# A change to a kernel

A Trainium2 kernel in Tile. Each change is traced through the code before it is run; then its result is given, and at the end why.

## The inputs

From the reference program:

~~~python
D_MODEL = 2048
BATCH = 1
SEQ = 512
DEPTH = 1
CHUNK = 64
N_MIXERS = 2
EPS = 1e-6
SSM_EXPAND = 2
D_INNER = SSM_EXPAND * D_MODEL
SSM_HEADDIM = 64
SSM_HEADS = D_INNER // SSM_HEADDIM
SSM_GROUPS = 8
SSM_HEADS_PER_GROUP = SSM_HEADS // SSM_GROUPS
SSM_STATE = 128
SSM_CONV = 4
SSD_CHUNK = CHUNK
CONV_DIM = D_INNER + 2 * SSM_GROUPS * SSM_STATE
SSM_IN = D_INNER + CONV_DIM + SSM_HEADS
DT_MIN = 1e-3
DT_MAX = 1e-1
POOL_EXPAND = 2
D_POOL = POOL_EXPAND * D_MODEL
POOL_WINDOWS = (2, 4, 8, 16)
POOL_GROUPS = len(POOL_WINDOWS)
POOL_GROUP_DIM = D_POOL // POOL_GROUPS
kernel_name = "hybrid_ssd_multiscale_pool_trunk"
_drawn_inputs = setup_inputs
def setup_inputs(seed: int = 0) -> dict:
    key = jax.random.key(seed)
    ks = jax.random.split(key, 20)
    n_a = (DEPTH + N_MIXERS - 1) // N_MIXERS
    n_b = DEPTH // N_MIXERS
    f32 = jnp.float32
    x = jax.random.normal(ks[0], (BATCH, SEQ, D_MODEL), f32)
    ln_g = 1.0 + 0.05 * jax.random.normal(ks[1], (DEPTH, D_MODEL), f32)
    final_g = 1.0 + 0.05 * jax.random.normal(ks[2], (D_MODEL,), f32)
    ssm_w_in = jax.random.normal(ks[3], (n_a, D_MODEL, SSM_IN), f32) * D_MODEL ** -0.5
    ssm_conv_w = jax.random.normal(ks[4], (n_a, SSM_CONV, CONV_DIM), f32) * SSM_CONV ** -0.5
    ssm_conv_b = 0.01 * jax.random.normal(ks[5], (n_a, CONV_DIM), f32)
    u_dt = jax.random.uniform(ks[6], (n_a, SSM_HEADS), f32)
    dt0 = jnp.exp(u_dt * (np.log(DT_MAX) - np.log(DT_MIN)) + np.log(DT_MIN))
    ssm_dt_bias = dt0 + jnp.log(-jnp.expm1(-dt0))
    ssm_a_log = jnp.log(jax.random.uniform(ks[7], (n_a, SSM_HEADS), f32, 1.0, 16.0))
    ssm_d = 1.0 + 0.1 * jax.random.normal(ks[8], (n_a, SSM_HEADS), f32)
    ssm_norm_g = 1.0 + 0.05 * jax.random.normal(ks[9], (n_a, D_INNER), f32)
    ssm_w_out = jax.random.normal(ks[10], (n_a, D_INNER, D_MODEL), f32) * D_INNER ** -0.5
    pool_w_in = jax.random.normal(ks[11], (n_b, D_MODEL, 2 * D_POOL), f32) * D_MODEL ** -0.5
    pool_w_group = jax.random.normal(ks[12], (n_b, POOL_GROUPS, POOL_GROUP_DIM, POOL_GROUP_DIM), f32) * POOL_GROUP_DIM ** -0.5
    pool_scale = 1.0 + 0.1 * jax.random.normal(ks[13], (n_b, D_POOL), f32)
    pool_w_out = jax.random.normal(ks[14], (n_b, D_POOL, D_MODEL), f32) * D_POOL ** -0.5
    return {"x": x, "ln_g": ln_g, "final_g": final_g,
            "ssm_w_in": ssm_w_in, "ssm_conv_w": ssm_conv_w, "ssm_conv_b": ssm_conv_b,
            "ssm_dt_bias": ssm_dt_bias, "ssm_a_log": ssm_a_log, "ssm_d": ssm_d,
            "ssm_norm_g": ssm_norm_g, "ssm_w_out": ssm_w_out,
            "pool_w_in": pool_w_in, "pool_w_group": pool_w_group,
            "pool_scale": pool_scale, "pool_w_out": pool_w_out}
def setup_inputs(seed=0):
    import zlib
    import numpy as np
    out = dict(_drawn_inputs(seed))
    spreads = {}
    factors = {'ssm_conv_b': 5.767}
    for name, (base, spread) in spreads.items():
        noise = np.random.default_rng([zlib.crc32(name.encode()), seed]).standard_normal(out[name].shape)
        drawn = base * np.exp(spread * noise) if base else spread * noise
        out[name] = __import__('jax').numpy.asarray(drawn.astype(out[name].dtype))
    for name, factor in factors.items():
        out[name] = (out[name] * factor).astype(out[name].dtype)
    return out
~~~

## The kernel

This version passes the check below.

~~~python
from contextlib import ExitStack
import numpy as np
import concourse.bass as bass
import concourse.tile as tile
from concourse import mybir
from concourse._compat import with_exitstack
from concourse.masks import make_identity
F32 = mybir.dt.float32
F32R = mybir.dt.float32r
AF = mybir.ActivationFunctionType
ALU = mybir.AluOpType
MANUAL = {mybir.EngineType.PE, mybir.EngineType.SP, mybir.EngineType.Pool}
P = 128
L = 512
DM = 2048
KT = DM // P
DI = 4096
G = 8
H = 64
HD = 64
NC = L // P
UPG = 4
NU = G * UPG
EPS = 1e-6
KH = KT // 2
LH = L // 2
@with_exitstack
def mamba_layer(ctx: ExitStack, tc: tile.TileContext, d: dict, out: bass.AP):
    nc = tc.nc
    V, S, T, Q = nc.vector, nc.scalar, nc.tensor, nc.gpsimd
    sl = slice(None)
    ctx.enter_context(tc.manual_schedule(engines=MANUAL))
    urgent = tc.high_priority
    const = ctx.enter_context(tc.tile_pool(name="const", bufs=1))
    wp = ctx.enter_context(tc.tile_pool(name="wp", bufs=3))
    dram = ctx.enter_context(tc.tile_pool(name="dram", bufs=1, space=bass.MemoryType.DRAM))
    def psum(name, bufs):
        return tc.tile_pool(name=name, bufs=bufs, space=bass.MemoryType.PSUM)
    ps_mm = ctx.enter_context(psum("ps_mm", 2))
    ph1 = ExitStack()
    sp = ph1.enter_context(tc.tile_pool(name="ssd", bufs=1))
    edge = ctx.enter_context(tc.tile_pool(name="edge", bufs=1, side="right"))
    edge.tile([P, 8], F32, name="edge")
    phx = ExitStack()
    xp = phx.enter_context(tc.tile_pool(name="xhat", bufs=1, side="right"))
    ps_q = ph1.enter_context(psum("ps_q", 1))
    ps_s = ph1.enter_context(psum("ps_s", 2))
    ps_tr = ph1.enter_context(psum("ps_tr", 1))
    ps_yd = ph1.enter_context(psum("ps_yd", 1))
    ps_yo = ph1.enter_context(psum("ps_yo", 1))
    lng = const.tile([P, KT], F32, name="lng")
    S.dma_start(lng, d["lng"])
    one = const.tile([P, 1], F32, name="one")
    V.memset(one, 1.0)
    S.activation(one, one, AF.Identity)
    par = const.tile([P, 48 * 5 + 2 * NU], F32, name="par")
    convw = par[:, 0:192].rearrange("p (t k) -> p t k", k=4)
    convb = par[:, 192:240]
    dskip = par[:, 240:240 + NU]
    ng = par[:, 240 + NU:240 + 2 * NU]
    dab = const.tile([P, 2 * H], F32, name="dab")
    dtb, expa = dab[:, 0:H], dab[:, H:2 * H]
    RB = {"ra": 3, "rb": 1, "rc": 2}
    def load_piece(src, shape, name="ra"):
        raw = wp.tile(shape, F32, name=name, bufs=RB[name])
        nc.sync.dma_start(raw, src)
        return raw
    def split_piece(raw, shape, pool, names=("hi", "lo"), bufs=None):
        hi = pool.tile(shape, F32R, name=names[0], bufs=bufs)
        lo = pool.tile(shape, F32R, name=names[1], bufs=bufs)
        S.copy(out=hi, in_=raw)
        V.tensor_tensor(out=lo, in0=raw, in1=hi, op=ALU.subtract)
        return hi, lo
    def rsqrt_small(dst, ssq, pool, n, width, tag, bufs=1):
        v = pool.tile([P, width], F32, name=f"{tag}_v", bufs=bufs)
        V.tensor_scalar(out=v, in0=ssq, scalar1=1.0 / n, scalar2=EPS, op0=ALU.mult, op1=ALU.add)
        r = pool.tile([P, width], F32, name=f"{tag}_r", bufs=bufs)
        S.activation(r, v, AF.Sqrt)
        V.reciprocal(r, r)
        t = pool.tile([P, width], F32, name=f"{tag}_t", bufs=bufs)
        V.tensor_tensor(out=t, in0=r, in1=r, op=ALU.mult)
        V.tensor_tensor(out=t, in0=t, in1=v, op=ALU.mult)
        V.tensor_scalar(out=t, in0=t, scalar1=-0.5, scalar2=1.5, op0=ALU.mult, op1=ALU.add)
        V.tensor_tensor(out=dst, in0=r, in1=t, op=ALU.mult)
    yscr = [dram.tile([P, UPG, L], F32, name=f"yscr{g}") for g in range(G)]
    cscr = dram.tile([H, L], F32, name="cscr")
    escr = dram.tile([H, 2 * P], F32, name="escr")
    NPL = 8
    seq = [(("B", 0), ("C", 0))]
    for u in range(NU):
        if u % UPG == 2 and u + 2 < NU:
            seq.append((("B", u // UPG + 1), ("C", u // UPG + 1)))
        seq.append((("x", u), ("z", u)))
    plain = [s for pair in (seq[0], seq[1], seq[2], seq[3]) for s in pair]
    quads = [pair if pair[0][0] == "B" else pair[::-1] for pair in seq[NPL // 2:]]
    tile_of = {"z": 0, "x": 32, "B": 64, "C": 72}
    QS = 28
    at = {s: i * KT for i, s in enumerate(plain)}
    for i, pair in enumerate(quads):
        for s in pair:
            at[s] = NPL * KT + i * QS
    END = NPL * KT + len(quads) * QS
    WSH = [P, 8, P]
    OSH = [P, 2, L]
    def every(*pairs):
        return [(s, pairs) for s in range(4)]
    blocks = [[(0, (0,))] + every(0, 1)[1:] + [(0, (1, 2))] + every(2)[1:], (2, 3), every(3, 12), (4, 5),
              every(13), every(14, 15)]
    wo_order = [(p, s) for blk in blocks[:-1] if type(blk) is list for s, pairs in blk for p in pairs]
    def n_pieces(blk):
        return sum(len(pairs) for _, pairs in blk) if type(blk) is list else 0
    QSH = [P, 4, LH]
    base = [END]
    for i, blk in enumerate(blocks):
        late = 4 if i == 0 or type(blocks[i - 1]) is tuple else 0
        base.append(base[-1] + (4 * QS if type(blk) is tuple else 8 * n_pieces(blk) + late))
    def wo_src(p, s):
        return d["wo"][p // 2, s, :, p % 2 * 2:p % 2 * 2 + 2, :]
    pieces = {}
    opieces = {}
    rtag = ("ra", "ra", "rb", "rc")
    def w_half(s, half):
        kind, i = s
        return d["wi"][tile_of[kind] + i, :, half * 8:half * 8 + 8, :]
    def get_piece(n):
        if n < 2 * NPL and n not in pieces:
            pieces[n] = split_piece(load_piece(w_half(plain[n // 2], n % 2), WSH, rtag[n % 4]), WSH, wp)
    def get_out(n, name="ra"):
        if n < len(wo_order) and n not in opieces:
            opieces[n] = split_piece(load_piece(wo_src(*wo_order[n]), OSH, name), OSH,
                                     *((op, ("oh", "ol")) if n % 4 == 3 else (wp,)))
    xh = xp.tile([P, KT, L], F32R, name="xh")
    xl = xp.tile([P, KT, L], F32R, name="xl")
    SSH = [P, 4, LH]
    xr = sp.tile([P, L + 48], F32, name="xr")
    def load_x(k2):
        raw = xp.tile([P, 2, L], F32, name=f"s{k2}")
        n = 2 if k2 else 1
        for j in range(0, 2, n):
            nc.sync.dma_start(raw[:, j:j + n, :], d["xT"][:, 2 * k2 + j:2 * k2 + j + n, :])
        return raw
    def split_x(k2, raw):
        for j in range(2):
            k = 2 * k2 + j
            S.activation(xh[:, k, :], raw[:, j, :], AF.Identity, scale=lng[:, k:k + 1])
            V.scalar_tensor_tensor(out=xl[:, k, :], in0=raw[:, j, :], scalar=lng[:, k:k + 1],
                                   in1=xh[:, k, :].bitcast(F32), op0=ALU.mult, op1=ALU.subtract)
    sx = const.tile([P, L], F32, name="sx")
    ssq = const.tile([P, 2 * NC], F32, name="ssq")
    def square_x(i):
        raw = xp.tile([P, DM // 2], F32, name=f"s{8 + i % 4}")
        nc.sync.dma_start(raw, d["x"][i // 2 * P:(i // 2 + 1) * P, (i % 2) * (DM // 2):(i % 2 + 1) * (DM // 2)])
        S.activation(raw, raw, AF.Square, accum_out=ssq[:, i:i + 1])
    def mm_k(ps, w, k8, k):
        hi, lo = w
        for n, (a, b) in enumerate(((hi, xh), (hi, xl), (lo, xh))):
            for c in (slice(0, LH), slice(LH, L)):
                T.matmul(ps[:, c], a[:, k8, :], b[:, k, c], start=k == 0 and n == 0 and c.start == 0,
                         stop=k == KT - 1 and n == 2 and c.stop == L, skip_group_check=True)
    ps_bc = [ps_yo.tile([P, L], F32, name="yo"), ps_yd.tile([P, L], F32, name="yd")]
    w0, raws, xraw, dts = {}, {}, {}, {}
    def bc_raw(t, half):
        raws[t, half] = wp.tile(WSH, F32, name=rtag[2 * half + t], bufs=RB[rtag[2 * half + t]])
        names, bufs = (("h1h", "h1l"), 1) if t and half else (("hi", "lo"), None)
        w0[t, half] = [wp.tile(WSH, F32R, name=n, bufs=bufs) for n in names]
    def bc_load(t, half, c):
        nc.sync.dma_start(raws[t, half][:, c, :], w_half(plain[t], half)[:, c, :])
    def bc_split(t, half, c):
        raw, (hi, lo) = raws[t, half], w0[t, half]
        S.copy(out=hi[:, c, :], in_=raw[:, c, :])
        V.tensor_tensor(out=lo[:, c, :], in0=raw[:, c, :], in1=hi[:, c, :], op=ALU.subtract)
    q0, q1 = slice(0, 4), slice(4, 8)
    for t in range(2):
        bc_raw(t, 0)
    bc_load(0, 0, q0)
    xraw[0] = load_x(0)
    bc_load(1, 0, q0)
    xraw[1] = load_x(1)
    bc_load(0, 0, q1)
    bc_load(1, 0, q1)
    xraw[2] = load_x(2)
    for k in range(KT):
        if k == 0:
            bc_split(0, 0, q0)
            split_x(0, xraw[0])
            bc_split(1, 0, q0)
        elif k % 2 == 0:
            split_x(k // 2, xraw[k // 2])
        if k >= 8:
            square_x(k - 8)
        if k == 2:
            for t in range(2):
                bc_split(t, 0, q1)
            xraw[3] = load_x(3)
        if k == 4:
            for t in range(2):
                bc_raw(t, 1)
                bc_load(t, 1, sl)
                if t == 0:
                    xraw[4] = load_x(4)
            xraw[5] = load_x(5)
        if k == 6:
            for t in range(2):
                bc_split(t, 1, q0)
            xraw[6] = load_x(6)
            xraw[7] = load_x(7)
        if k == 8:
            for t in range(2):
                bc_split(t, 1, q1)
        if k == 10:
            nc.sync.dma_start(par, d["par"])
            get_piece(4)
            wd = xp.tile([P, KT, HD], F32, name="s0")
            nc.sync.dma_start(wd, d["wdt"])
            nc.sync.dma_start(dab, d["dab"].partition_broadcast(P))
        if k == 12:
            get_piece(5)
        for t in range(2):
            mm_k(ps_bc[t], w0[t, k // 8], k % 8, k)
    ident = const.tile([P, P], F32, name="ident")
    make_identity(nc, ident)
    mask = const.tile([P, 3, P], F32, name="mask")
    Q.memset(mask, 1.0)
    for i in (0, 1):
        Q.affine_select(out=mask[:, i, :], in_=mask[:, i, :], compare_op=ALU.is_ge, fill=0.0, base=0,
                        pattern=[[1, P]], channel_multiplier=-1)
    tri = mask[:, 0, :]
    ones = const.tile([P, P], F32, name="ones")
    Q.memset(ones, 1.0)
    Q.memset(xr[:, 0:3], 0.0)
    rtok = const.tile([P, NC], F32, name="rtok")
    rbc = const.tile([P, L], F32, name="rbc")
    def x_norm():
        st4 = const.tile([P, NC], F32, name="st4")
        V.tensor_tensor(out=st4, in0=ssq[:, 0::2], in1=ssq[:, 1::2], op=ALU.add)
        rsqrt_small(rtok, st4, const, DM, NC, "rx")
        diag = sp.tile([P, NC, P], F32, name="z", bufs=2)
        for c in range(NC):
            V.tensor_scalar(out=diag[:, c, :], in0=ident, scalar1=rtok[:, c:c + 1], scalar2=None, op0=ALU.mult)
        def rest():
            prb = ps_tr.tile([P, L], F32, name="tr")
            for c in range(NC):
                T.matmul(prb[:, c * P:(c + 1) * P], ones, diag[:, c, :], start=True, stop=True)
            V.tensor_copy(out=rbc, in_=prb)
        return rest
    dt = const.tile([P, NC, H], F32, name="dt")
    cs = const.tile([P, NC, H], F32, name="cs")
    nwl = const.tile([P, NC, H], F32, name="nwl")
    win = const.tile([P, 2, H], F32, name="win")
    dts["raw"] = wd
    def dt_load():
        wd = dts["raw"]
        wa = [sp.tile([P, KT // 2, P], F32R, name=n) for n in ("csb", "m")]
        for i in range(2):
            c = slice(i * 8, i * 8 + 8)
            S.copy(out=wa[i][:, :, 0:H], in_=wd[:, c, :])
            V.tensor_tensor(out=wa[i][:, :, H:P], in0=wd[:, c, :], in1=wa[i][:, :, 0:H], op=ALU.subtract)
        dts["w"] = wa
    def dt_mm():
        ps = ps_tr.tile([P, L], F32, name="tr")
        for k in range(KT):
            w = dts["w"][k // 8][:, k % 8, :]
            T.matmul(ps, w, xh[:, k, :], start=k == 0, stop=False)
            T.matmul(ps, w, xl[:, k, :], start=False, stop=k == KT - 1)
        dr = sp.tile([P, L], F32, name="sn")
        with urgent():
            V.tensor_tensor(out=dr, in0=ps, in1=rbc, op=ALU.mult)
        dts["r"] = dr
    def dt_softplus():
        pt = ps_tr.tile([P, NC, P], F32, name="tr")
        for c in range(NC):
            T.transpose(pt[:, c, :], dts["r"][:, c * P:(c + 1) * P], ident)
        t0 = sp.tile([P, NC, H], F32, name="z", bufs=2)
        t1 = sp.tile([P, NC, H], F32, name="bt", bufs=2)
        t2 = sp.tile([P, NC, H], F32, name="z", bufs=2)
        with urgent():
            V.tensor_tensor(out=t0, in0=pt[:, :, 0:H], in1=dtb.unsqueeze(1).to_broadcast([P, NC, H]), op=ALU.add)
            V.tensor_tensor(out=t0, in0=pt[:, :, H:P], in1=t0, op=ALU.add)
        V.scalar_tensor_tensor(out=t1, in0=t0, scalar=-1.0, in1=t0, op0=ALU.mult, op1=ALU.max)
        S.activation(t1, t1, AF.Exp, scale=-1.0)
        V.tensor_scalar(out=t2, in0=t1, scalar1=2.0, scalar2=None, op0=ALU.add)
        V.reciprocal(t2, t2)
        V.tensor_tensor(out=t1, in0=t1, in1=t2, op=ALU.mult)
        V.tensor_tensor(out=t2, in0=t1, in1=t1, op=ALU.mult)
        q = sp.tile([P, NC, H], F32, name="bt", bufs=2)
        V.tensor_scalar(out=q, in0=t2, scalar1=1.0 / 17, scalar2=None, op0=ALU.mult)
        for n in (15, 13, 11, 9, 7, 5, 3):
            V.scalar_tensor_tensor(out=q, in0=q, scalar=1.0 / n, in1=t2, op0=ALU.add, op1=ALU.mult)
        V.scalar_tensor_tensor(out=q, in0=q, scalar=1.0, in1=t1, op0=ALU.add, op1=ALU.mult)
        V.tensor_scalar(out=t0, in0=t0, scalar1=0.0, scalar2=None, op0=ALU.max)
        V.scalar_tensor_tensor(out=dt, in0=q, scalar=2.0, in1=t0, op0=ALU.mult, op1=ALU.add)
        S.activation(expa, expa, AF.Exp)
        V.scalar_tensor_tensor(out=t1, in0=dt, scalar=-1.0, in1=expa.unsqueeze(1).to_broadcast([P, NC, H]),
                               op0=ALU.mult, op1=ALU.mult)
        dts["a"] = t1
    def dt_cumul():
        pc = ps_tr.tile([P, NC, H], F32, name="tr")
        T.matmul(pc, tri, dts["a"], start=True, stop=True)
        with urgent():
            V.tensor_copy(out=cs, in_=pc)
    def dt_sums():
        pl = ps_tr.tile([P, NC, H], F32, name="tr")
        T.matmul(pl, ones, dts["a"], start=True, stop=True)
        with urgent():
            V.tensor_tensor(out=nwl, in0=pl, in1=cs, op=ALU.subtract)
            V.tensor_tensor(out=win[:, 0, :], in0=nwl[:, 0, :], in1=pl[:, 1, :], op=ALU.add)
        V.tensor_copy(out=win[:, 1, :], in_=nwl[:, 1, :])
        S.activation(win, win, AF.Exp)
    def dt_spread():
        pct = ps_tr.tile([H, NC, P], F32, name="tr")
        for c in range(NC):
            T.transpose(pct[:, c, :], cs[:, c, :], ident)
        cst = sp.tile([H, NC, P], F32, name="sn")
        with urgent():
            V.tensor_copy(out=cst, in_=pct)
        nc.sync.dma_start(cscr, cst.rearrange("h c l -> h (c l)"))
        ec = sp.tile([H, 2, P], F32, name="m")
        S.activation(ec[:, 0, :], cst[:, 2, :], AF.Exp)
        S.activation(ec[:, 1, :], cst[:, 3, :], AF.Exp, bias=cst[:, 2, P - 1:P])
        nc.sync.dma_start(escr, ec.rearrange("h c l -> h (c l)"))
    def conv_silu(t, name):
        ca = sp.tile([P, L], F32, name=name, bufs=2)
        V.tensor_scalar(out=ca, in0=xr[:, 3:L + 3], scalar1=convw[:, t, 3:4], scalar2=convb[:, t:t + 1],
                        op0=ALU.mult, op1=ALU.add)
        for k in range(3):
            V.scalar_tensor_tensor(out=ca, in0=xr[:, k:k + L], scalar=convw[:, t, k:k + 1], in1=ca,
                                   op0=ALU.mult, op1=ALU.add)
        with urgent():
            S.activation(ca, ca, AF.Silu)
        return ca
    def normed(ps):
        V.tensor_tensor(out=xr[:, 3:L + 3], in0=ps, in1=rbc, op=ALU.mult)
    def split(src, shape, name, bufs=1):
        hi = sp.tile(shape, F32R, name=name + "h", bufs=bufs)
        lo = sp.tile(shape, F32R, name=name + "l", bufs=bufs)
        S.copy(out=hi, in_=src)
        V.tensor_tensor(out=lo, in0=src, in1=hi, op=ALU.subtract)
        return hi, lo
    gr = [dict() for _ in range(G)]
    un = [dict() for _ in range(NU)]
    def g_b(g):
        gr[g]["B"] = conv_silu(32 + g, "bc")
    def g_bt(g):
        pbt = ps_tr.tile([P, 2, P], F32, name="tr")
        for c in range(2):
            T.transpose(pbt[:, c, :], gr[g]["B"][:, c * P:(c + 1) * P], ident)
        Bt = sp.tile([P, 2, P], F32, name="bt", bufs=2)
        with urgent():
            S.copy(out=Bt, in_=pbt)
        gr[g]["Bt"] = Bt
    def g_c(g):
        gr[g]["C"] = conv_silu(40 + g, "bc")
        gr[g]["Cs"] = split(gr[g]["C"][:, LH:L], [P, LH], "cst", 2)
    def g_cb(g, i):
        if i == 0:
            gr[g]["cbm"] = sp.tile([P, 2, 3, P], F32, name="cbm")
        B, C = gr[g]["B"], gr[g]["C"]
        pcb = (ps_yo if i else ps_yd).tile([P, 3, P], F32, name="yo" if i else "yd")
        s0 = slice(i * 2 * P, i * 2 * P + P)
        s1 = slice(i * 2 * P + P, (i + 1) * 2 * P)
        T.matmul(pcb[:, 0::2, :], B[:, s0], C[:, i * 2 * P:(i + 1) * 2 * P], start=True, stop=True)
        T.matmul(pcb[:, 1, :], B[:, s1], C[:, s1], start=True, stop=True)
        with urgent():
            V.tensor_tensor(out=gr[g]["cbm"][:, i], in0=pcb, in1=mask, op=ALU.mult)
    def u_load(u):
        csb = sp.tile([P, 2, L], F32, name="csb")
        nc.sync.dma_start(csb, cscr[2 * u:2 * u + 2, :].partition_broadcast(P))
        ecs = sp.tile([P, 2 * P], F32, name="ecs", bufs=3)
        for hh in range(2):
            nc.sync.dma_start(ecs[hh * HD:hh * HD + HD, :], escr[2 * u + hh, :].partition_broadcast(HD))
        un[u]["csb"], un[u]["ecs"] = csb, ecs
    def u_decay(u):
        csb, h0, cbm = un[u]["csb"], 2 * u, gr[u // UPG]["cbm"]
        m = sp.tile([P, 2, 6, P], F32, name="m")
        for i in range(2):
            for hh in range(2):
                h = h0 + hh
                la = csb[:, hh, i * 2 * P:i * 2 * P + P]
                lb = csb[:, hh, i * 2 * P + P:(i + 1) * 2 * P]
                S.activation(m[:, i, hh, :], la, AF.Relu, scale=-1.0, bias=cs[:, 2 * i, h:h + 1])
                S.activation(m[:, i, 2 + hh, :], lb, AF.Relu, scale=-1.0, bias=cs[:, 2 * i + 1, h:h + 1])
                S.activation(m[:, i, 4 + hh, :], lb, AF.Exp, bias=nwl[:, 2 * i, h:h + 1])
        S.activation(m[:, :, 0:4, :], m[:, :, 0:4, :], AF.Exp, scale=-1.0)
        m6 = m.rearrange("p c (b h) l -> p (c b) h l", h=2)
        V.tensor_tensor(out=m6, in0=m6, op=ALU.mult,
                        in1=cbm.rearrange("p c b l -> p (c b) l").unsqueeze(2).to_broadcast([P, 6, 2, P]))
        un[u]["m"] = m
    def u_x(u):
        un[u]["xs"] = conv_silu(u, "xs")
    def u_xt(u):
        xs, h0 = un[u]["xs"], 2 * u
        pt = ps_tr.tile([P, NC, 2, HD], F32, name="tr")
        for c in range(NC):
            T.transpose(pt[:, c], xs[:, c * P:(c + 1) * P], ident)
        xd = sp.tile([P, NC, 2, HD], F32, name="xd")
        with urgent():
            V.tensor_tensor(out=xd, in0=pt, in1=dt[:, :, h0:h0 + 2].unsqueeze(3).to_broadcast([P, NC, 2, HD]),
                            op=ALU.mult)
        xw = sp.tile([P, 2, 2, HD], F32, name="xw")
        V.tensor_tensor(out=xw, in0=xd[:, 0:2],
                        in1=win[:, :, h0:h0 + 2].unsqueeze(3).to_broadcast([P, 2, 2, HD]), op=ALU.mult)
        un[u]["xd"], un[u]["xw"] = xd, xw
    def u_state(u):
        pyo = ps_yo.tile([P, 3, P], F32, name="yo")
        Bt, xw = gr[u // UPG]["Bt"], un[u]["xw"]
        for c in range(2):
            T.matmul(pyo[:, 2, :], Bt[:, c, :], xw[:, c].rearrange("p h d -> p (h d)"), start=c == 0, stop=c == 1)
        if u == 0:
            sp.tile([P, 16], F32, name="gap")
        with urgent():
            un[u]["sts"] = split(pyo[:, 2, :], [P, P], "sts")
        un[u]["pyo"] = pyo
    def u_yd(u):
        pyd = ps_yd.tile([P, 2, 2 * P], F32, name="yd")
        xs, x, m = un[u]["xs"], un[u]["xd"], un[u]["m"]
        for i in range(2):
            for hh in range(2):
                r = slice(hh * HD, hh * HD + HD)
                T.matmul(pyd[r, i, :], x[:, 2 * i, hh, :], m[:, i, hh::4, :],
                         start=i == 0, stop=False, skip_group_check=True)
            for hh in range(2):
                r = slice(hh * HD, hh * HD + HD)
                T.matmul(pyd[r, i, P:2 * P], x[:, 2 * i + 1, hh, :], m[:, i, 2 + hh, :],
                         start=False, stop=i == 1, skip_group_check=True)
        y = xs
        V.scalar_tensor_tensor(out=y, in0=xs, scalar=dskip[:, u:u + 1], in1=pyd.rearrange("p c l -> p (c l)"),
                               op0=ALU.mult, op1=ALU.add)
        un[u]["y"], un[u]["pyd"] = y, pyd.rearrange("p c l -> p (c l)")
    def u_yo(u):
        y, ecs, z = un[u]["y"], un[u]["ecs"], un[u]["z"]
        pyo = un[u]["pyo"].rearrange("p b l -> p (b l)")[:, 0:2 * P]
        (ah, al), (bh, bl) = un[u]["sts"], gr[u // UPG]["Cs"]
        T.matmul(pyo, ah, bh, start=True, stop=False)
        T.matmul(pyo, ah, bl, start=False, stop=False)
        T.matmul(pyo, al, bh, start=False, stop=True)
        V.tensor_tensor(out=ecs, in0=pyo, in1=ecs, op=ALU.mult)
        V.tensor_tensor(out=y[:, 2 * P:L], in0=y[:, 2 * P:L], in1=ecs, op=ALU.add)
        V.tensor_tensor(out=z, in0=y, in1=z, op=ALU.mult)
        nc.sync.dma_start(yscr[u // UPG][:, u % UPG, :], z)
        if u == 0:
            S.activation(sx, z, AF.Square)
        else:
            y2 = un[u]["pyd"]
            S.activation(y2, z, AF.Square)
            V.tensor_tensor(out=sx, in0=sx, in1=y2, op=ALU.add)
    lo_, hi_ = slice(0, LH), slice(LH, L)
    form = {}
    def x_forms(g, j):
        k = 4 * g + 2 * j
        n1, n2 = [(sp if n in ("csb", "m") else wp).tile([P, 2, L], F32, name=n, bufs=1)
                  for n in (("csb", "m"), ("h1h", "h1l"))[j]]
        for n, k0 in ((n1, k), (n2, KH + k)):
            nc.sync.dma_start(n, d["xT"][:, k0:k0 + 2, :])
            for i in range(2):
                S.activation(n[:, i, :], n[:, i, :], AF.Identity, scale=lng[:, k0 + i:k0 + i + 1])
        if j == 0:
            for f, s in ((1, 0), (2, 4), (4, 8)):
                form[f, g] = [xp.tile(SSH, F32R, name=f"s{s + 2 * g + i}") for i in range(2)]
        jj = slice(2 * j, 2 * j + 2)
        t = wp.tile([P, 2, 2, LH], F32, name="rc", bufs=2)
        t1, t2 = t[:, 0], t[:, 1]
        def put(f, t):
            hi, lo = [x[:, jj, :] for x in form[f, g]]
            S.copy(out=hi, in_=t)
            V.tensor_tensor(out=lo, in0=t, in1=hi, op=ALU.subtract)
        V.tensor_tensor(out=t1, in0=n2[:, :, hi_], in1=n1[:, :, hi_], op=ALU.subtract)
        V.scalar_tensor_tensor(out=t2, in0=t1, scalar=-1.0, in1=n1[:, :, lo_], op0=ALU.mult, op1=ALU.subtract)
        put(1, t1)
        V.scalar_tensor_tensor(out=t1, in0=t2, scalar=-1.0, in1=n2[:, :, lo_], op0=ALU.mult, op1=ALU.subtract)
        put(2, t2)
        put(4, t1)
    def x_form3(j):
        kk = slice(2 * j, 2 * j + 2)
        h, lo = xh[:, kk, hi_], xl[:, kk, hi_]
        t = xr[:, 3:L + 3].rearrange("p (k l) -> p k l", k=2)
        V.tensor_tensor(out=t, in0=xh[:, kk, lo_], in1=h, op=ALU.subtract)
        V.tensor_tensor(out=t, in0=t, in1=xl[:, kk, lo_], op=ALU.add)
        V.tensor_tensor(out=t, in0=t, in1=lo, op=ALU.subtract)
        S.copy(out=h, in_=t)
        V.tensor_tensor(out=lo, in0=t, in1=h, op=ALU.subtract)
    def q_src(n, half, tile_):
        if n < len(quads):
            return w_half(quads[n][tile_], half), WSH
        i, s = divmod(n - len(quads), 4)
        return d["wq"][oquads[i][half], s, tile_], QSH
    def q_split(n, f, own=False):
        raw = qs[n][f]
        with urgent() if n >= len(quads) else ExitStack():
            qs[n, f] = split_piece(raw, WSH if n < len(quads) else QSH, wp, *((("h1h", "h1l"), 1) if own else ()))
    def q_load(n, f, half, tile_, name):
        qs.setdefault(n, {})[f] = load_piece(*q_src(n, half, tile_), name)
    def q_fetch(n, f, old, half, tile_):
        raw = qs[n][old]
        nc.gpsimd.dma_start(raw, q_src(n, half, tile_)[0], accum_op=ALU.add)
        qs[n][f] = raw
    def q_add(n, f, old, other):
        raw = qs[n][old]
        V.tensor_tensor(out=raw, in0=raw, in1=qs[n][other], op=ALU.add)
        qs[n][f] = raw
    qs = {}
    oquads = [blk for blk in blocks if type(blk) is tuple]
    def q_events(n, b, last, e=0, t1=0, lone=False):
        for o, f, a in ((-38 - e, q_load, ("R11", 0, 0, "ra")), (-23 - e, q_split, ("R11", True)),
                        (-23 - e, q_fetch, ("T1", "R11", 0, 1)), (-3 - e // 2 - t1, q_split, ("T1",)),
                        (-12 - e // 2, q_load, ("R22", 1, 1, "rc")), (1 - e // 2, q_add, ("T2", "T1", "R22")),
                        *(((5, q_split, ("R22",)), (9, q_split, ("T2",))) if lone else
                          ((5, q_split, ("T2",)), (9, q_split, ("R22",)))),
                        (-8, q_load, ("R21", 1, 0, "rc")), (12, q_add, ("T4", "T2", "R21")),
                        (13, q_split, ("R21",)),
                        (-7, q_load, ("R12", 0, 1, "rb")), (-7, q_fetch, ("T3", "R12", 1, 1)),
                        (17, q_split, ("T3",)), (23 if last else 29, q_split, ("T4",))):
            add(b + o, f, n, *a)
    def operand(f, k):
        if f in (1, 2, 4):
            return [x[:, k % 4, :] for x in form[f, k // 4]]
        k0, tt = {11: (0, lo_), 3: (0, hi_), 12: (KH, lo_), 22: (KH, hi_)}[f]
        return [x[:, k0 + k, tt] for x in (xh, xl)]
    def product(ps, w, f, first, step):
        for k in range(KH):
            if k % 2 == 0:
                run(step + k // 2)
            hi, lo = w()
            ah, al = operand(f, k)
            T.matmul(ps, hi[:, k, :], ah, start=first and k == 0, stop=False, skip_group_check=True)
            T.matmul(ps, hi[:, k, :], al, start=False, stop=False, skip_group_check=True)
            T.matmul(ps, lo[:, k, :], ah, start=False, stop=k == KH - 1, skip_group_check=True)
    def gate(u, ps, first=False):
        z = sp.tile([P, L], F32, name="z", bufs=2)
        with urgent() if first else ExitStack():
            V.tensor_tensor(out=z, in0=ps, in1=rbc, op=ALU.mult)
        S.activation(z, z, AF.Silu)
        un[u]["z"] = z
    def pair(n, prev):
        b = NPL * KT + n * QS
        (kp, ip), (kq, iq) = quads[n]
        s_, r_ = ps_s.tile([P, L], F32, name="S")[:, lo_], ps_q.tile([P, LH], F32, name="R")
        sn = sp.tile([P, 2, LH], F32, name="sn")
        zq = xr[:, 3:L + 3]
        W = lambda f: lambda: qs[n, f]
        A = ps_mm.tile([P, L], F32, name="mm")
        def first(step):
            product(s_, W("R11"), 11, True, step)
            with urgent():
                S.copy(out=A[:, lo_], in_=s_)
        def second(step):
            product(r_, W("T1"), 1, True, step)
            with urgent():
                S.copy(out=sn[:, 1, :], in_=r_)
        if prev:
            first(b)
            second(b + 4)
            prev(b + 8)
        else:
            second(b)
            first(b + 4)
            for i in range(8, 12):
                run(b + i)
        def third(step):
            product(r_, W("R22"), 4, False, step)
        def fourth(step):
            product(s_, W("T2"), 2, False, step)
            with urgent():
                S.copy(out=sn[:, 0, :], in_=s_)
        for f, step in zip((fourth, third) if prev else (third, fourth), (b + 12, b + 16)):
            f(step)
        with urgent():
            V.tensor_tensor(out=zq[:, lo_], in0=r_, in1=sn[:, 0, :], op=ALU.add)
        product(A[:, lo_], W("R21"), 12, False, b + 20)
        product(s_, W("T3"), 3, False, b + 24)
        with urgent():
            V.tensor_tensor(out=zq[:, hi_], in0=s_, in1=sn[:, 1, :], op=ALU.add)
            S.copy(out=A[:, hi_], in_=s_)
        V.scalar_tensor_tensor(out=zq, in0=zq, scalar=-1.0, in1=rbc, op0=ALU.mult, op1=ALU.mult)
        (g_c if kq == "C" else u_x)(iq)
        def last(step):
            product(A[:, hi_], W("T4"), 22, False, step)
            if kp == "B":
                with urgent():
                    normed(A)
                g_b(ip)
            else:
                gate(ip, A, True)
            qs.pop(n)
        return last
    ev = {}
    def add(step, f, *a):
        ev.setdefault(step, []).append((f, a))
    for g in range(1, G):
        for i in range(2):
            add(at["x", 4 * g] + 34, g_cb, g, i)
        add(at["x", 4 * g] + 34, g_bt, g)
    steps = {0: [66, 71, 63, 75, 87, 92], 1: [56, 65, 50, 68, 86, 92], NU - 1: [36, 46, 44, 65, 65, 71]}
    for u in range(NU):
        w = steps.get(u, [42, 54, 44, 72, 72, 78])
        for f in (3, 4, 5, 0, 2, 1):
            add(at["x", u] + w[f], (u_load, u_decay, u_xt, u_state, u_yd, u_yo)[f], u)
    for n in range(len(quads)):
        q_events(n, NPL * KT + n * QS, n == len(quads) - 1, 0 if n else 14, lone=not n)
    for i in range(4):
        add(49 + 7 * i, x_forms, i // 2, i % 2)
        add(114 + 4 * i, x_form3, i)
    def run(step):
        for f, a in ev.pop(step, ()):
            f(*a)
    def finish(n, ps):
        kind, i = plain[n]
        if kind == "z":
            gate(i, ps)
        else:
            normed(ps)
            {"B": g_b, "C": g_c, "x": u_x}[kind](i)
    def split_y(yr, k, h, lo):
        S.activation(h, yr, AF.Identity, scale=ng[:, k:k + 1])
        V.scalar_tensor_tensor(out=lo, in0=yr, scalar=ng[:, k:k + 1], in1=h.bitcast(F32), op0=ALU.mult,
                               op1=ALU.subtract)
    YB = {0: "h1", 1: "ya", 2: "yb", 3: "ya", 12: "yb", 13: "ya", 14: "yb", 15: "yc"}
    def load_y(p):
        n = YB[p]
        pool = wp if n == "h1" else op if n == "ya" else fp
        early = p in (0, 2)
        yr = (wp if early else op).tile([P, 2, L], F32, name="ra" if early else "yr", bufs=RB["ra"] if early else 2)
        nc.sync.dma_start(yr, yscr[p // 2][:, p % 2 * 2:p % 2 * 2 + 2, :])
        h, lo = [pool.tile([P, 2, L], F32R, name=n + c, bufs=1) for c in "hl"]
        for j in range(2):
            split_y(yr[:, j, :], 2 * p + j, h[:, j, :], lo[:, j, :])
        ys[p] = h, lo
    ys = {}
    add(END - QS + 8, load_y, 0)
    add(END - 9, get_out, 0, "rc")
    add(END - 4, get_out, 1, "rb")
    b0 = 2 * KT
    st = {}
    def norm_a():
        with urgent():
            st["rest"] = x_norm()
    def norm_b():
        with urgent():
            st["rest"]()
        finish(0, ps_bc[0])
        finish(1, ps_bc[1])
        finish(2, st["x0"])
    add(b0 + 3, dt_load)
    add(b0 + 10, norm_a)
    add(b0 + 16, norm_b)
    add(b0 + 18, dt_mm)
    add(b0 + 44, g_bt, 0)
    add(b0 + 26, dt_softplus)
    add(b0 + 37, g_cb, 0, 0)
    add(b0 + 37, g_cb, 0, 1)
    add(b0 + 59, dt_cumul)
    add(b0 + 62, dt_sums)
    add(b0 + 64, dt_spread)
    for n in range(2, NPL):
        ps = None
        for k in range(KT):
            if k % 8 == 0:
                get_piece(2 * n + k // 8 + 2)
            run(n * KT + k)
            if ps is None:
                ps = (ps_mm.tile([P, L], F32, name="mm") if n % 2 == 0 else
                      ps_s.tile([P, L], F32, name="S"))
            mm_k(ps, pieces[2 * n + k // 8], k % 8, k)
            if k % 8 == 7:
                del pieces[2 * n + k // 8]
        if n == 2:
            st["x0"] = ps
        else:
            finish(n, ps)
    prev = None
    for n in range(len(quads)):
        prev = pair(n, prev)
    step = END
    yform = {}
    yraw = {}
    def y_fetch(i, j):
        yraw[i, j] = n1, n2 = [op.tile([P, 2, L], F32, name="yr", bufs=2) for _ in range(2)]
        for n, g in zip((n1, n2), oquads[i]):
            nc.sync.dma_start(n, yscr[g][:, 2 * j:2 * j + 2, :])
            for k in range(2):
                kk = 4 * g + 2 * j + k
                S.activation(n[:, k, :], n[:, k, :], AF.Identity, scale=ng[:, kk:kk + 1])
    def y_forms(i, j):
        n1, n2 = yraw.pop((i, j))
        if j == 0:
            if i == 0:
                op.tile([P, 16], F32, name="gap")
            for f in YF:
                yform[i, f] = [op.tile(QSH, F32R, name=f"f{f}{c}") for c in "hl"]
            if i == 0:
                op.tile([P, 32], F32, name="gap1")
        jj = slice(2 * j, 2 * j + 2)
        t = fp.tile([P, 2, 2, LH], F32, name="yt")
        t1, t2 = t[:, 0], t[:, 1]
        def put(f, t):
            hi, lo = [x[:, jj, :] for x in yform[i, f]]
            S.copy(out=hi, in_=t)
            V.tensor_tensor(out=lo, in0=t, in1=hi, op=ALU.subtract)
        put(11, n1[:, :, lo_])
        V.tensor_tensor(out=t1, in0=n2[:, :, hi_], in1=n1[:, :, hi_], op=ALU.subtract)
        put(1, t1)
        V.scalar_tensor_tensor(out=t2, in0=t1, scalar=-1.0, in1=n1[:, :, lo_], op0=ALU.mult, op1=ALU.subtract)
        V.tensor_tensor(out=n1[:, :, hi_], in0=n1[:, :, lo_], in1=n1[:, :, hi_], op=ALU.subtract)
        V.scalar_tensor_tensor(out=t1, in0=t2, scalar=-1.0, in1=n2[:, :, lo_], op0=ALU.mult, op1=ALU.subtract)
        put(4, t1)
        put(2, t2)
        put(12, n2[:, :, lo_])
        put(3, n1[:, :, hi_])
        put(22, n2[:, :, hi_])
    YF = (11, 1, 4, 2, 12, 3, 22)
    def oproduct(ps, i, w, f, first, step):
        yh, yl = yform[i, f]
        for t in range(2):
            tt = slice(t * P, (t + 1) * P)
            for k in range(4):
                if k % 2 == 0:
                    run(step + 2 * t + k // 2)
                hi, lo = w()
                st, en = first and t == 0 and k == 0, k == 3
                T.matmul(ps[:, t, :], yh[:, k, tt], hi[:, k, :], start=st, stop=False, skip_group_check=True)
                T.matmul(ps[:, t, :], yl[:, k, tt], hi[:, k, :], start=False, stop=False, skip_group_check=True)
                T.matmul(ps[:, t, :], yh[:, k, tt], lo[:, k, :], start=False, stop=en, skip_group_check=True)
    def opair(i, s, b, prev):
        n = len(quads) + 4 * i + s
        s_, r_ = [ps_o.tile([P, 2, LH], F32, name="mm") for _ in range(2)]
        W = lambda f: lambda: qs[n, f]
        c = [slice(s * L + h * LH, s * L + h * LH + LH) for h in range(2)]
        p0, p1 = acc[:, 0:2, c[0]], acc[:, 2:4, c[0]]
        q0, q1 = acc[:, 0:2, c[1]], acc[:, 2:4, c[1]]
        A0 = ps_mm.tile([P, 2, LH], F32, name="mm")
        def first(step):
            oproduct(s_, i, W("R11"), 11, True, step)
            with urgent():
                S.copy(out=A0, in_=s_)
        def second(step):
            oproduct(r_, i, W("T1"), 1, True, step)
            with urgent():
                V.tensor_tensor(out=q1, in0=q1, in1=r_, op=ALU.subtract)
        if prev:
            first(b)
            second(b + 4)
            prev(b + 8)
        else:
            second(b)
            first(b + 4)
            for k in range(8, 12):
                run(b + k)
        def third(step):
            oproduct(r_, i, W("R22"), 4, False, step)
            V.tensor_tensor(out=q0, in0=q0, in1=r_, op=ALU.subtract)
        def fourth(step):
            oproduct(s_, i, W("T2"), 2, False, step)
            with urgent():
                V.tensor_tensor(out=q0, in0=q0, in1=s_, op=ALU.subtract)
        for f, at_ in zip((fourth, third) if prev else (third, fourth), (b + 12, b + 16)):
            f(at_)
        oproduct(A0, i, W("R21"), 12, False, b + 20)
        V.tensor_tensor(out=p0, in0=p0, in1=A0, op=ALU.add)
        oproduct(s_, i, W("T3"), 3, False, b + 24)
        A1 = ps_mm.tile([P, 2, LH], F32, name="mm")
        with urgent():
            S.copy(out=A1, in_=s_)
        V.tensor_tensor(out=q1, in0=q1, in1=s_, op=ALU.subtract)
        def last(step):
            oproduct(A1, i, W("T4"), 22, False, step)
            V.tensor_tensor(out=p1, in0=p1, in1=A1, op=ALU.add)
            qs.pop(n)
        return last
    def mm_o(ps, w, y, t, first, last):
        tt = slice(t * P, (t + 1) * P)
        for k in range(2):
            hi, lo, yh, yl = w[0][:, k, :], w[1][:, k, :], y[0][:, k, tt], y[1][:, k, tt]
            T.matmul(ps, yh, hi, start=first and k == 0, stop=False)
            T.matmul(ps, yh, lo, start=False, stop=False)
            T.matmul(ps, yl, hi, start=False, stop=last and k == 1)
    def y_norm():
        pssq = ps_tr.tile([P, L], F32, name="tr")
        for c in range(NC):
            T.matmul(pssq[:, c:c + 1], sx[:, c * P:(c + 1) * P], ones[:, 0:1], start=True, stop=True)
        rsqrt_small(ry, pssq[:, 0:NC], const, DI, NC, "ry")
        V.tensor_scalar(out=rms, in0=pssq[:, 0:NC], scalar1=1.0 / DI, scalar2=EPS, op0=ALU.mult, op1=ALU.add)
        V.tensor_tensor(out=rms, in0=rms, in1=ry, op=ALU.mult)
    ry = const.tile([P, NC], F32, name="ry")
    rms = const.tile([P, NC], F32, name="rms")
    add(max(ev) + 8, y_norm)
    wlast = []
    def residual(t, s):
        xt = fp.tile([P, L], F32, name="xt", bufs=2)
        nc.sync.dma_start(xt, d["x"][t * P:(t + 1) * P, s * L:(s + 1) * L])
        a = acc[:, t, s * L:(s + 1) * L]
        V.scalar_tensor_tensor(out=a, in0=xt, scalar=rms[:, t:t + 1], in1=a, op0=ALU.mult, op1=ALU.add)
    def last_piece(i):
        raw = load_piece(wo_src(14 + i % 2, i // 2), OSH)
        hi, lo = [op.tile(OSH, F32R, name=f"f{YF[i]}{c}" if i < 7 else "o" + c) for c in "hl"]
        S.copy(out=hi, in_=raw)
        V.tensor_tensor(out=lo, in0=raw, in1=hi, op=ALU.subtract)
        wlast.append((hi, lo))
    m = 0
    for i, blk in enumerate(blocks):
        if type(blk) is tuple:
            for s in range(4):
                q_events(len(quads) + 4 * m + s, base[i] + s * QS, s == 3, 0, 3 if s == 0 else 0, s == 0)
            for j in range(2):
                add(base[i] - ((50, 32), (54, 32))[m][j], y_fetch, m, j)
                add(base[i] - ((39, 24), (47, 24))[m][j], y_forms, m, j)
            m += 1
    sb = [i for i, blk in enumerate(blocks) if type(blk) is tuple]
    for i in range(16):
        add(base[sb[0]] + 4 + 16 * i, residual, i % 4, i // 4)
    for st, p in ((base[1] + 80, 3), (base[1] + 90, 12), (base[3] + 60, 13),
                  (base[3] + 80, 14), (base[4] + 8, 15)):
        add(st, load_y, p)
    for i in range(7):
        add(base[4] - QS + 5 + 5 * i, last_piece, i)
    for i in sb:
        n0 = sum(n_pieces(b) for b in blocks[:i])
        add(base[i + 1] - 9, get_out, n0, "rc")
        add(base[i + 1] - 4, get_out, n0 + 1, "rb")
    first = [ps_s.tile([P, L], F32, name="S"), ps_mm.tile([P, L], F32, name="mm")]
    for t in range(2):
        for k in range(2):
            run(step)
            step += 1
        mm_o(first[t], opieces[0], ys[0], t, True, True)
    prev(step)
    prev = None
    step += 4
    phx.close()
    op = ctx.enter_context(tc.tile_pool(name="op", bufs=1, side="right"))
    acc = op.tile([P, NC, DM], F32, name="acc")
    ps_o = None
    fp = None
    n0 = 0
    m = 0
    for kb, blk in enumerate(blocks[:-1]):
        if type(blk) is tuple:
            assert step == base[kb], (step, base[kb])
            for s in range(4):
                prev = opair(m, s, step, prev)
                step += QS
            m += 1
            continue
        end = n0 + n_pieces(blk) + (n_pieces(blocks[kb + 1]) if kb + 2 < len(blocks) else 0)
        for s, pairs in blk:
            ps = [None] * NC
            for p in pairs:
                for n in range(n0 + 1, min(n0 + 4, end)):
                    get_out(n)
                if kb == 0 and n0 == 0:
                    load_y(1)
                for t in range(NC):
                    if p == pairs[0]:
                        ps[t] = first.pop(0) if first else (ps_o or (ps_s, ps_mm)[t % 2]).tile(
                            [P, L], F32, name="mm" if ps_o or t % 2 else "S")
                    if kb or n0 or t > 1:
                        for k in range(2):
                            run(step)
                            step += 1
                        mm_o(ps[t], opieces[n0], ys[p], t, p == pairs[0], p == pairs[-1])
                    if p == pairs[-1]:
                        a = acc[:, t, s * L:(s + 1) * L]
                        with urgent():
                            if kb == 0 and 0 in pairs:
                                S.copy(out=a, in_=ps[t])
                            else:
                                V.tensor_tensor(out=a, in0=ps[t], in1=a, op=ALU.add)
                    if prev and t > 0:
                        prev(step)
                        step += 4
                        prev = None
                del opieces[n0]
                n0 += 1
                if n0 == 7:
                    ph1.close()
                    ps_o = ctx.enter_context(psum("ps_o", 6))
                    fp = ctx.enter_context(tc.tile_pool(name="fp", bufs=1))
                    load_y(2)
                    fg = fp.tile([P, DM], F32, name="fg")
                    nc.sync.dma_start(fg, d["fg"].partition_broadcast(P))
    assert not ev, ev
    last_piece(7)
    for t in range(NC):
        ss = fp.tile([P, 4], F32, name="ss", bufs=2)
        for s in range(4):
            ps = ps_o.tile([P, L], F32, name="mm")
            for i in range(2):
                mm_o(ps, wlast[2 * s + i], ys[14 + i], t, i == 0, i == 1)
            a = acc[:, t, s * L:(s + 1) * L]
            V.tensor_tensor(out=a, in0=ps, in1=a, op=ALU.add)
            sq = fp.tile([P, L], F32, name="sq", bufs=2)
            S.activation(sq, a, AF.Square, scale=ry[:, t:t + 1], accum_out=ss[:, s:s + 1])
            V.tensor_tensor(out=acc[:, max(t - 1, 0), s * L:(s + 1) * L], in0=a, in1=fg[:, s * L:(s + 1) * L],
                            op=ALU.mult)
        xg = acc[:, max(t - 1, 0), :]
        s1 = fp.tile([P, 1], F32, name="s1", bufs=2)
        V.tensor_reduce(out=s1, in_=ss, axis=mybir.AxisListType.X, op=ALU.add)
        ro = fp.tile([P, 1], F32, name="ro", bufs=2)
        rsqrt_small(ro, s1, fp, DM, 1, "ro", 2)
        V.tensor_tensor(out=ro, in0=ro, in1=ry[:, t:t + 1], op=ALU.mult)
        n = 2 if t < NC - 1 else 4
        for i in range(n):
            c = slice(i * (DM // n), (i + 1) * (DM // n))
            if i < n - 1:
                V.tensor_scalar(out=xg[:, c], in0=xg[:, c], scalar1=ro, scalar2=None, op0=ALU.mult)
            else:
                S.activation(xg[:, c], xg[:, c], AF.Identity, scale=ro)
            (nc.sync, nc.scalar)[i // (n - 1)].dma_start(out[t * P:(t + 1) * P, c], xg[:, c])
def layout(x, ln_g, final_g, w_in, conv_w, conv_b, dt_bias, a_log, dsk, norm_g, w_out):
    c = np.ascontiguousarray
    w = w_in[0]
    return {
        "x": c(x[0]),
        "xT": c(x[0].T.reshape(KT, P, L).transpose(1, 0, 2)),
        "lng": c(ln_g[0].reshape(KT, P).T),
        "fg": c(final_g),
        "wi": c(w[:, :10240].reshape(KT, P, 80, P).transpose(2, 1, 0, 3)),
        "wdt": c(w[:, 10240:].reshape(KT, P, H).transpose(1, 0, 2)),
        "par": c(np.concatenate([conv_w[0].reshape(4, 48, P).transpose(2, 1, 0).reshape(P, 192),
                                 conv_b[0].reshape(48, P).T, np.repeat(dsk[0], HD).reshape(NU, P).T,
                                 norm_g[0].reshape(NU, P).T], axis=1)),
        "dab": c(np.concatenate([dt_bias[0], a_log[0]])),
        "wq": c(w_out[0].reshape(G, 4, P, 4, 2, L // 2).transpose(0, 3, 4, 2, 1, 5)),
        "wo": c(w_out[0].reshape(G, 4, P, 4, L).transpose(0, 3, 2, 1, 4)),
    }
def kernel(x, ln_g, final_g, ssm_w_in, ssm_conv_w, ssm_conv_b, ssm_dt_bias, ssm_a_log, ssm_d,
           ssm_norm_g, ssm_w_out, **unused):
    import concourse.bacc as bacc
    from concourse.bass_utils import run_bass_kernel_spmd
    arrays = layout(*[np.asarray(a) for a in (x, ln_g, final_g, ssm_w_in, ssm_conv_w, ssm_conv_b,
                                              ssm_dt_bias, ssm_a_log, ssm_d, ssm_norm_g, ssm_w_out)])
    nc = bacc.Bacc("TRN2", target_bir_lowering=False, num_devices=1, dynamic_dma_scratch_size=1024)
    d = {n: nc.dram_tensor(f"in_{n}", a.shape, mybir.dt.from_np(a.dtype), kind="ExternalInput").ap()
         for n, a in arrays.items()}
    out = nc.dram_tensor("out", (L, DM), F32, kind="ExternalOutput").ap()
    with tile.TileContext(nc) as tc:
        mamba_layer(tc, d, out)
    r = run_bass_kernel_spmd(nc, [{f"in_{n}": a for n, a in arrays.items()}], core_ids=[0])
    return r.results[0]["out"].reshape(1, L, DM)
~~~

## The check

Each version is built for the chip and then run in the instruction-level simulator with its race detector on. The run must end, and the outputs must be finite and agree with the reference within bounds. A version can fail by a data race, a semaphore race, a deadlock, NaN or inf, wrong values, a read of memory that it has not written, or a refusal by the build. The simulator fills memory that was never written with NaN and refuses most reads of bytes that still belong to an earlier tile. Tile gives a tile its slot at its first write; tiles of one tag take their slots in the order in which the code first writes them, while other ready work may be reordered; a deadlock over slots is found when the kernel is built.

## Change 1, to the kernel above

~~~diff
--- before.py
+++ after.py
@@ -124,7 +124,9 @@
         return d["wi"][tile_of[kind] + i, :, half * 8:half * 8 + 8, :]
     def get_piece(n):
         if n < 2 * NPL and n not in pieces:
-            pieces[n] = split_piece(load_piece(w_half(plain[n // 2], n % 2), WSH, rtag[n % 4]), WSH, wp)
+            raw = load_piece(w_half(plain[n // 2], n % 2), WSH, rtag[n % 4])
+            with urgent():
+                pieces[n] = split_piece(raw, WSH, wp)
     def get_out(n, name="ra"):
         if n < len(wo_order) and n not in opieces:
             opieces[n] = split_piece(load_piece(wo_src(*wo_order[n]), OSH, name), OSH,
@@ -535,7 +537,7 @@
         (kp, ip), (kq, iq) = quads[n]
         s_, r_ = ps_s.tile([P, L], F32, name="S")[:, lo_], ps_q.tile([P, LH], F32, name="R")
         sn = sp.tile([P, 2, LH], F32, name="sn")
-        zq = xr[:, 3:L + 3]
+        zq = sn.rearrange("p h l -> p (h l)") if n == 0 else xr[:, 3:L + 3]
         W = lambda f: lambda: qs[n, f]
         A = ps_mm.tile([P, L], F32, name="mm")
         def first(step):
@@ -570,7 +572,7 @@
         with urgent():
             V.tensor_tensor(out=zq[:, hi_], in0=s_, in1=sn[:, 1, :], op=ALU.add)
             S.copy(out=A[:, hi_], in_=s_)
-        V.scalar_tensor_tensor(out=zq, in0=zq, scalar=-1.0, in1=rbc, op0=ALU.mult, op1=ALU.mult)
+        V.scalar_tensor_tensor(out=xr[:, 3:L + 3], in0=zq, scalar=-1.0, in1=rbc, op0=ALU.mult, op1=ALU.mult)
         (g_c if kq == "C" else u_x)(iq)
         def last(step):
             product(A[:, hi_], W("T4"), 22, False, step)
@@ -589,9 +591,9 @@
         for i in range(2):
             add(at["x", 4 * g] + 34, g_cb, g, i)
         add(at["x", 4 * g] + 34, g_bt, g)
-    steps = {0: [66, 71, 63, 75, 87, 92], 1: [56, 65, 50, 68, 86, 92], NU - 1: [36, 46, 44, 65, 65, 71]}
+    steps = {0: [66, 71, 63, 104, 104, 114], 1: [56, 76, 72, 108, 108, 114], NU - 1: [36, 46, 44, 65, 65, 71]}
     for u in range(NU):
-        w = steps.get(u, [42, 54, 44, 72, 72, 78])
+        w = steps.get(u, [12 if u > 2 and u % UPG == 2 else 42, 54, 44, 72, 72, 78])
         for f in (3, 4, 5, 0, 2, 1):
             add(at["x", u] + w[f], (u_load, u_decay, u_xt, u_state, u_yd, u_yo)[f], u)
     for n in range(len(quads)):
@@ -627,7 +629,7 @@
     ys = {}
     add(END - QS + 8, load_y, 0)
     add(END - 9, get_out, 0, "rc")
-    add(END - 4, get_out, 1, "rb")
+    add(END - 7, get_out, 1, "rb")
     b0 = 2 * KT
     st = {}
     def norm_a():
~~~

### Trace

1. The diff, hunk by hunk.
- `get_piece`: the same load; the `split_piece` now sits under `urgent()`. Touches wp tags `ra/rb/rc`, `hi`, `lo`.
- `pair`: for `n == 0`, `zq` is a flat view of `sn` (SBUF, `[P, 512]`) instead of `xr[:, 3:L+3]`.
- `pair`: the final scale now always writes `xr[:, 3:L+3]`, reading `zq`.
- `steps`: units 0 and 1 get new steps for `u_decay`, `u_xt`, `u_state`, `u_yd`, `u_yo`. Touches `xd`, `xw`, `m`, `sts`, `yo`, `yd`.
- default `w`: `u_load` moves from 42 to 12 for `u > 2 and u % UPG == 2`. Touches `csb` (1 slot), `ecs` (3 slots), and the SP queue.
- `get_out` 1 moves from `END - 4` to `END - 7`. Touches `rb`, `hi`, `lo`.

2. `get_piece`. Does the priority alter data? ACT and DVE are not in `MANUAL`, so only their ready work is reordered. The raw tile still comes from `load_piece`, and the splits read it through a tracked dependence. The tag order hi, lo is unchanged. Closed.

3. `zq` as a view of `sn` in pair 0. `V.tensor_tensor(out=zq[:, lo_], in0=r_, in1=sn[:, 0, :])` overwrites `sn[:, 0, :]` element for element with the same address pattern, and `zq[:, hi_]` does likewise with `sn[:, 1, :]`. The halves are disjoint: the first write covers elements 0..255, while `sn[:, 1, :]` is elements 256..511. Is `sn[:, 1, :]` still intact when it is read? `second` wrote it, and nothing writes it in between. Each of these instructions has one PSUM input (`r_` or `s_`) and one SBUF input, which is legal. The last instruction reads `sn` and `rbc`, both in SBUF from partition 0, and writes `xr`, which `u_x` reads through `conv_silu`. For n > 0, input and output are the same address as before. `xr[:, 0:3]` keeps its zeros. Closed.

4. Positions. `plain` is B0, C0, x0, z0, x1, z1, B1, C1, so at x0 = 32 and x1 = 64; quads start at 128 with 28 steps each. Quad order: u2, u3, u4, u5, BC2, u6, u7, ... The new steps give:
- u0: xt 95, load 98, decay 103, state and yd 136, yo 146.
- u1: load 120, xt 136, decay 140, state and yd 172, yo 178.
- u2: load 170, xt 172, decay 182, state and yd 200, yo 206.

5. Is anything with one slot overtaken there? At step 136 the `add` order puts u0's `u_state` and `u_yd` before u1's `u_xt`, so `xd` and `xw` are read before they are reused. `m` of u0 is read at 136 and u1's is written at 140. `csb` of u0 is read at 103 and reloaded at 120, and u1's is read at 140 and reloaded at 170. At step 172 u1's entries precede u2's xt. `yo` of u0 lives 136..146, u1's 172..178, u2's 200..206, and `g_cb(1)` comes at 184+34 = 218. `xs` has two slots: u2's is made at the end of pair 0 (about 156), after u0's yo at 146. `z` of u2 is made in `last` at about 168, also after 146. `cbm` of group 0 is read last by u3's decay at 210, before 218. These all close.

6. Early load, a middle unit. u6 is quad 5: at = 268, load at 280. The previous unit u5 is quad 3: at = 212, load 254, decay 266. So u5's `csb` has been read before the slot is asked for again. `ecs` holds u4 (to 262), u5 (to 290) and u6, within 3 slots. u7 loads at 296+42 = 338, after u6's decay at 322. The same spacing holds while a B/C quad stands between the two units.

7. Early load, the last trip. Does every u with `u % UPG == 2` have that extra quad? The condition in `seq` is `if u % UPG == 2 and u + 2 < NU`. For u = 30, 32 < 32 is false, so no B/C quad precedes u30. Counting: u26 is quad 30, u27 is 31, u28 is 32, u29 is 33, u30 is 34, u31 is 35 (36 quads, END = 1136). Hence at u29 = 128+33*28 = 1052 and at u30 = 1080. `steps` overrides only 0, 1 and 31, so u30 takes the 12. Its load runs at 1092 and its decay at 1134. u29's load stays at 1094 and its decay at 1106.

8. So u30's `csb` is first written before u29's, in a tag with one slot: `csb = sp.tile([P, 2, L], F32, name="csb")` in a pool of `bufs=1`. Could this be harmless reordering? SP is in `MANUAL`, so its DMAs keep code order: u30's `csb` load, then its `ecs`, then u29's `csb` load. u28's `csb` is read at 1078, so u30's load takes the slot.

9. Who frees that slot? Only the readers of u30's `csb`, which are the Relu and Exp activations in `u_decay(30)`. They write u30's `m`, tag `m`, also one slot. u29's `m` is created by `u_decay(29)` at 1106, before u30's at 1134, and tiles of one tag are first written in code order. So u30's `m` waits for u29's `m` to be written and released by `u_yd(29)` at 1124.

10. `u_decay(29)` reads `la = csb[:, hh, ...]` of u29's `csb`, whose DMA waits for the slot u30 holds. The cycle: u29 `csb` load → release of u30 `csb` → `u_decay(30)` → slot of u30 `m` → u29 `m` → `u_decay(29)` → u29 `csb` load. Could ACT run `u_decay(30)` first because ACT is not manual? No: the `m` tag order forbids it. PE also meets `u_yd(29)` at 1124 before anything of u30's decay. The cycle does not depend on timing.

11. `get_out` 1 at 1129. The last pair starts at b = 1108. `rb` held R12/T3, whose split is at b+17 = 1125, so the raw is free. In the `hi` tag the order becomes R21 (b+13), T3 (b+17), out0 (1127), out1 (1129), T4 (b+23 = 1131). With three slots, out1 takes R21's (product at b+20..23) and T4 takes T3's (b+24..27). T4 is multiplied only after END, in `prev(step)`. No cycle here.

12. Space: no new tile or shape is added, so the build is not refused for room.

13. Weighing: hunks 1 to 3 and 6 close, and the new steps for units 0 and 1 close. The early load of u30 swaps it with u29's in the one-slot tag `csb`, against the code order of the one-slot tag `m`. This cycle is certain on every schedule and would be found while the kernel is built, before any value is computed. The forecast is a deadlock over slots.

Verdict before the run: it deadlocks (chance of passing: 3 in 100).

### Result

The version deadlocked.

~~~text
DeadlockException: Deadlock detected!
Tile csb_10958 (needed by I-10959, InstDMACopy from kernel.py::369) is waiting for a slot of tag 'csb' (without tag= or offset=, a tile's tag is its name) of pool 'ssd' (bufs=1); all of that tag's slots are held by csb_10936.
Tile z_11222 (needed by I-11223, InstTensorTensor from kernel.py::532) is waiting for a slot of tag 'z' (without tag= or offset=, a tile's tag is its name) of pool 'ssd' (bufs=2); all of that tag's slots are held by z_10650, z_10933.
If the tiles on a line above must be live at the same time, raise bufs= for their tag or give some of them another tag.
  line 936, in kernel: with tile.TileContext(nc) as tc:
~~~

## Trying a fix

Steps 7 to 10 found it: `csb_10936` is u30's tile, requested at 1092, and `csb_10958` is u29's, requested at 1094. The `z_11222` line is likely a consequence: u28's store of `z` on SP queues behind the blocked load. The early offset must require `u + 2 < NU`.

~~~diff
--- before.py
+++ after.py
@@ -594,5 +594,5 @@
     steps = {0: [66, 71, 63, 104, 104, 114], 1: [56, 76, 72, 108, 108, 114], NU - 1: [36, 46, 44, 65, 65, 71]}
     for u in range(NU):
-        w = steps.get(u, [12 if u > 2 and u % UPG == 2 else 42, 54, 44, 72, 72, 78])
+        w = steps.get(u, [12 if u > 2 and u % UPG == 2 and u + 2 < NU else 42, 54, 44, 72, 72, 78])
         for f in (3, 4, 5, 0, 2, 1):
             add(at["x", u] + w[f], (u_load, u_decay, u_xt, u_state, u_yd, u_yo)[f], u)
~~~

u30 loads at 1122 again, after u29's decay at 1106 and before its own at 1134; u31 loads at 1144. Units 6 to 26 keep the early load, each 14 steps after the previous decay, because a B/C quad precedes them. No tile grows. The remaining risk is a fault hidden behind the deadlock, in the moved steps of units 0 and 1 or in `get_out` 1 at 1129; their recounted slot orders close, so passing is likely. Chance of passing: 90 in 100.

The patched version passed the check.

The run confirms the repair in the simulator; the patched version was not run on a chip. It cures the order of the loads and gives up only u30's early load. The early load of units 6, 10, 14, 18, 22 and 26, the `sn` view, the new steps of units 0 and 1, `urgent()` and the moved `get_out` passed together; none of them was run alone. The z reading remains likely.

## Why change 1 failed

The deciding rule comes from the check's text: tiles of one tag are first written in the order in which the code writes them, so a one-slot tag cannot serve a later unit's load before an earlier one's while another one-slot tag orders their readers the other way. Before the change, the offset 42 for both u29 and u30 placed their loads at 1094 and 1122, with `u_decay(29)` at 1106 between.

On a chip. The build stops while the instructions are being ordered, so no program exists and nothing reaches a chip.

The trace in hindsight. Steps 7 to 10 decided it and hold. Step 1 is wrong in one detail that decides nothing: unit 0 keeps its old steps for `u_decay` (71) and `u_xt` (63); of the two units, only unit 1 gets new ones for them, as the numbers of step 4 show. The trace did not mention the z wait, which likely follows from the blocked SP queue.

The patched version keeps the `urgent()` of step 2, the `sn` view of step 3, the new steps of units 0 and 1 and the `get_out` 1 of step 11 at 1129, so its pass agrees with the trace's closing of them, though together and not one by one.

To carry over. When a load into a one-slot tag is moved earlier by a rule on the unit number, compute its absolute step against the previous unit's load for every unit the rule selects, above all the last one, where the schedule's own condition may leave out the gap the rule counts on.
